# A change to a kernel

A Trainium2 kernel in Tile. Each change is traced through the code before it is run; then its result is given, and at the end why.

## The inputs

From the reference program:

~~~python
D_MODEL = 1024
BATCH = 1
SEQ = 256
DEPTH = 2
GRID_W = 64
CTX_LEN = 256
CHUNK = 128
EPS = 1e-6
ROPE_THETA = 10000.0
N_MOD = 9
A_WIDTH = D_MODEL // 2
A_GROUPS = 8
A_GROUP_DIM = A_WIDTH // A_GROUPS
ATT_HEADS = 8
ATT_KV_HEADS = 2
ATT_GROUP = ATT_HEADS // ATT_KV_HEADS
ATT_HEAD_DIM = (D_MODEL // 2) // ATT_HEADS
ATT_Q = ATT_HEADS * ATT_HEAD_DIM
ATT_KV = ATT_KV_HEADS * ATT_HEAD_DIM
EVEN_IN = 2 * A_WIDTH + ATT_Q + 2 * ATT_KV
EVEN_CAT = A_WIDTH + ATT_Q
ML_HEADS = 8
ML_QK_DIM = (D_MODEL // 2) // ML_HEADS
ML_V_DIM = D_MODEL // ML_HEADS
ML_QK = ML_HEADS * ML_QK_DIM
ML_V = ML_HEADS * ML_V_DIM
CONV_WIDTH = 3
ODD_IN = 2 * ML_QK + 2 * ML_V + 4 * ML_HEADS
FFN_HIDDEN = ((8 * D_MODEL // 3 + 127) // 128) * 128
N_EVEN = (DEPTH + 1) // 2
N_ODD = DEPTH // 2
kernel_name = "hybrid_gmlp_gqa_mlstm_dit_trunk"
_drawn_inputs = setup_inputs
def setup_inputs(seed: int = 0) -> dict:
    key = jax.random.key(seed)
    ks = jax.random.split(key, 24)
    def nrm(k, shape, scale=1.0):
        return jax.random.normal(k, shape, jnp.float32) * scale
    d, f = D_MODEL, FFN_HIDDEN
    gi = nrm(ks[18], (N_ODD, 2, ML_HEADS), 0.1)
    gf = jnp.linspace(3.0, 6.0, ML_HEADS, dtype=jnp.float32) + nrm(ks[19], (N_ODD, 2, ML_HEADS), 0.1)
    ml_gate_b = jnp.stack([gi[:, 0], gf[:, 0], gi[:, 1], gf[:, 1]], axis=1).reshape(N_ODD, 4 * ML_HEADS)
    return {
        "x": nrm(ks[0], (BATCH, SEQ, d)),
        "c": nrm(ks[1], (BATCH, d)),
        "ctx": nrm(ks[2], (BATCH, CTX_LEN, d)),
        "c_ctx": nrm(ks[3], (d,)),
        "mod_w": nrm(ks[4], (DEPTH, d, N_MOD * d), 0.5 * d ** -0.5),
        "mod_b": nrm(ks[5], (DEPTH, N_MOD * d), 0.1),
        "norm_g": 1.0 + nrm(ks[6], (DEPTH, 3, d), 0.1),
        "ffn_w13": nrm(ks[7], (DEPTH, 2, d, 2 * f), d ** -0.5),
        "ffn_w2": nrm(ks[8], (DEPTH, 2, f, d), f ** -0.5),
        "ab_w_in": nrm(ks[9], (N_EVEN, d, EVEN_IN), d ** -0.5),
        "ab_gate_norm_g": 1.0 + nrm(ks[10], (N_EVEN, A_WIDTH), 0.1),
        "ab_spatial_w": nrm(ks[11], (N_EVEN, A_GROUPS, CHUNK, CHUNK), CHUNK ** -0.5),
        "ab_spatial_b": 1.0 + nrm(ks[12], (N_EVEN, A_GROUPS, CHUNK), 0.1),
        "ab_q_norm_g": 1.0 + nrm(ks[13], (N_EVEN, ATT_HEAD_DIM), 0.1),
        "ab_k_norm_g": 1.0 + nrm(ks[14], (N_EVEN, ATT_HEAD_DIM), 0.1),
        "ab_w_out": nrm(ks[15], (N_EVEN, EVEN_CAT, d), EVEN_CAT ** -0.5),
        "ml_w_in": nrm(ks[16], (N_ODD, d, ODD_IN), d ** -0.5),
        "ml_conv_w": nrm(ks[17], (N_ODD, CONV_WIDTH, 2 * ML_QK), CONV_WIDTH ** -0.5),
        "ml_gate_b": ml_gate_b,
        "ml_out_norm_g": 1.0 + nrm(ks[20], (N_ODD, ML_V), 0.1),
        "ml_w_out": nrm(ks[21], (N_ODD, ML_V, d), ML_V ** -0.5),
        "final_norm_g": 1.0 + nrm(ks[22], (d,), 0.1),
    }
def setup_inputs(seed=0):
    import zlib
    import numpy as np
    out = dict(_drawn_inputs(seed))
    spreads = {}
    factors = {'ab_gate_norm_g': 3.298,
     'ab_spatial_b': 3.44,
     'ab_q_norm_g': 8.0,
     'ab_k_norm_g': 8.0,
     'ml_out_norm_g': 3.347}
    for name, (base, spread) in spreads.items():
        noise = np.random.default_rng([zlib.crc32(name.encode()), seed]).standard_normal(out[name].shape)
        drawn = base * np.exp(spread * noise) if base else spread * noise
        out[name] = jnp.asarray(drawn.astype(out[name].dtype))
    for name, factor in factors.items():
        out[name] = (out[name] * factor).astype(out[name].dtype)
    return out
~~~

## The kernel

This version passes the check below. Parts that the changes do not touch are left out, as marked.

~~~python
from contextlib import ExitStack
import concourse.bass as bass
import concourse.tile as tile
from concourse import mybir
from concourse.masks import make_identity
from concourse._compat import with_exitstack
F32 = mybir.dt.float32
F32R = mybir.dt.float32r
AF = mybir.ActivationFunctionType
ALU = mybir.AluOpType
AX = mybir.AxisListType
PSUM = bass.MemoryType.PSUM
P = 128
D = 1024
KD = D // P
T = 512
HT = 256
FH = 2816
KF = FH // P
# ... lines 20 to 27 stand in the diff
AHEAD = 2
OUT_STEPS = {6: 2, 7: 2, 8: 2}
@with_exitstack
def tile_trunk(
    ctx: ExitStack,
# ... lines 33 to 37 left out
    mod_w: bass.AP,
# ... lines 39 to 57 left out
):
    nc = tc.nc
    act = nc.scalar
    dve = nc.vector
    pool = nc.gpsimd
    pe = nc.tensor
# ... lines 64 to 70 stand in the diff
    def bank(name="ps"):
        return mm.tile([P, 512], F32, tag="mm", name=name)
    def abank(name="pa"):
        return aux.tile([P, 512], F32, tag="aux", name=name)
    def wraw(src, k0, nk, c0, ncol, p=None):
        raw = (p or rawp).tile([P, 2048], F32, tag="raw", name="raw", bufs=7 if p else 4)
        v = raw[:, : nk * ncol].rearrange("p (k c) -> p k c", c=ncol)
        nc.sync.dma_start(
            out=v,
# ... lines 80 to 88 stand in the diff
        dve.tensor_tensor(lo, view, hi.bitcast(F32), op=ALU.subtract)
        return hi, lo
    def mm3(ps, ah, al, bh, bl, start, stop):
        pe.matmul(ps, ah, bh, start=start, stop=False)
        pe.matmul(ps, ah, bl, start=False, stop=False)
        pe.matmul(ps, al, bh, start=False, stop=stop)
    def tr(out_ps, in_sb, n=P):
        pe.transpose(out_ps, in_sb, ident[:n, :n])
    def rstd_of(dst, src, scale):
        n = dst.shape[-1]
        dve.tensor_scalar(dst, src, scale, EPS, op0=ALU.mult, op1=ALU.add)
# ... lines 100 to 110 left out
    xin = xstack.enter_context(tc.tile_pool(name="xin", bufs=4))
    hT = const.tile([P, KD, T], F32, name="hT")
    def load_x(t):
        src = x[0] if t < 2 else cx[0]
# ... lines 115 to 117 left out
    def load_mod(k):
        raw = xin.tile([P, KD, 2, P], F32, tag="raw", name="mod0", bufs=7)
# ... lines 120 to 130 left out
    rows = xin.tile([84, P], F32, tag="rows", name="rows", bufs=1)
# ... lines 132 to 134 left out
    nc.sync.dma_start(out=rows[80:84], in_=gate_g[0].rearrange("(r p) -> r p", p=P))
    brs = []
    for l in range(2):
        br = xin.tile([72, P], F32, tag="brows", name="brows", bufs=2)
# ... lines 139 to 145 stand in the diff
        sq = xin.tile([P, D], F32, tag="raw", name="sq", bufs=7)
        act.activation(sq, xt, AF.Square, accum_out=stat[:, t : t + 1])
        for g in range(2):
            pt = bank("xT_ps")
            for j in range(4):
                k = g * 4 + j
                tr(pt[:, j * P : (j + 1) * P], xt[:, k * P : (k + 1) * P])
            dve.tensor_copy(
                hT[:, g * 4 : (g + 1) * 4, t * P : (t + 1) * P],
                pt.rearrange("p (j t) -> p j t", j=4),
            )
# ... lines 157 to 164 stand in the diff
    convw = cols[:, 56:80].rearrange("p (j r) -> p j r", j=3)
    gateg = cols[:, 80:84]
    modb = const.tile([P, 2, 72], F32, name="modb")
    def columns():
        ps = abank("cols_ps")
        tr(ps[:, :84], rows, 84)
        for l in range(2):
            tr(ps[:, 128 + l * 72 : 200 + l * 72], brs[l], 72)
        dve.tensor_copy(cols, ps[:, :84])
        dve.tensor_copy(modb, ps[:, 128:272].rearrange("p (l r) -> p l r", l=2))
    modT = [const.tile([P, 72, 2], F32, name=f"modT{l}") for l in range(2)]
    def mod_round(k, raw):
        ps = abank("mod_ps")
        for i in range(4):
            for j in range(4):
# ... lines 180 to 186 stand in the diff
                    tile_position=(0, 32 * j),
# ... lines 188 to 194 stand in the diff
        part = tmp.tile([P, 2, 2], F32, tag="mod_part", name="mod_part")
        pv = pt[:, :P].rearrange("p (k v c) -> p k v c", k=2, v=2)[:, :, :, 0:2]
        bb = modb[:, 0, k : 2 * KD : KD].unsqueeze(2).to_broadcast([P, 2, 2])
        dve.tensor_tensor(part, pv[:, 0], bb, op=ALU.add)
        dve.tensor_tensor(modT[0][:, k : 2 * KD : KD, :], pv[:, 1], part, op=ALU.add)
    filler = []
    group = {}
    current = [None]
    turn = [None]
# ... lines 204 to 226 stand in the diff
                onehot[:, MAXG - 1 - m : MAXG + 31 - m],
                acc[:, v, hf * 256 : (hf + 1) * 256],
                start=(m == 0),
                stop=(m == n - 1),
                tile_position=(0, 32 * j),
# ... lines 232 to 243 stand in the diff
                pt[:, :256].rearrange("p (b v h i) -> p v i h b", b=2, v=2, h=2)[:, v, :n],
# ... lines 245 to 250 stand in the diff
                if current[0] is None:
                    if not filler or filler[0] > until[0]:
                        return
                    turn[0] = filler.pop(0)
                    current[0] = mod_round_dve(*turn[0], hidp[0])
                with tc.high_priority(offset=LEAD):
                    done = next(current[0], "end") == "end"
                if done:
                    current[0] = None
                    if n == 1 and not more:
                        return
                    continue
# ... lines 263 to 268 stand in the diff
                break
            fill(1)
        return modT[l][:, v * 8 : (v + 1) * 8, :]
    def new_z(n=T):
        return tuple(zp.tile([P, KD, T + 2], F32R, tag=tag, name=tag)[:, :, :n] for tag in ("zhi", "zlo"))
    def stats_from(acc, half):
        part, last = acc["sum"], acc["last"][half]
        st = abank("st_ps")
        for t in range(2):
            c0 = half * HT + t * P
            pe.matmul(st[:, t : t + 1], part[:, c0 : c0 + P], ones[:, 0:1], start=True, stop=False)
# ... lines 280 to 282 left out
    def poke():
        if pend:
            pend.pop(0)()
    def settle():
        while pend:
            poke()
# ... lines 289 to 299 left out
    def norm_z(l, i, half, bc, A, ks, z):
        B = mvec(l, 3 * i)
        sl = slice(half * HT, (half + 1) * HT)
        for k in ks:
            t = tmp.tile([P, HT], F32, tag="nt", name="nt", bufs=3)
            dve.scalar_tensor_tensor(
                t, hT[:, k, sl], A[:, k, half : half + 1], bc[:, :HT], op0=ALU.mult, op1=ALU.mult
            )
            act.activation(z[0][:, k, sl], t, AF.Identity, bias=B[:, k, half : half + 1])
            dve.scalar_tensor_tensor(
                z[1][:, k, sl],
                t,
                B[:, k, half : half + 1],
                z[0][:, k, sl].bitcast(F32),
                op0=ALU.add,
                op1=ALU.subtract,
# ... lines 316 to 326 stand in the diff
    def new_A(l, i):
        A = tmp.tile([P, KD, 2], F32, tag="normA", name="normA")
        norm_A(A, l, i, slice(0, KD))
        return A
    def resid(acc, d, ps, c0, n, gate):
        for half in range(2):
            a, b = max(c0, half * HT), min(c0 + n, (half + 1) * HT)
            if a >= b:
                continue
            dve.scalar_tensor_tensor(
                hT[:, d, a:b],
                ps[:, a - c0 : b - c0],
                gate[:, d, half : half + 1],
                hT[:, d, a:b],
# ... lines 341 to 355 stand in the diff
        return {"sum": tmp.tile([P, T], F32, tag="acc", name="acc", bufs=1), "last": {}}
    class Next:
        def __init__(self, l, i, halves=2):
            self.l, self.i, self.halves = l, i, halves
            self.z = None
        def prep(self):
            if self.z is None:
                self.z = new_z(T if self.halves == 2 else T + 2)
                self.A = new_A(self.l, self.i)
        def feature(self, d):
            if self.halves == 2:
                return
            if self.z is None:
                self.prep()
                B = mvec(self.l, 3 * self.i)[:, :, 0:1].to_broadcast([P, KD, 2])
# ... lines 371 to 378 left out
        def half(self, acc, half):
            if half >= self.halves:
                return
            self.prep()
            got = {}
            def stats():
                got["rs"] = rstd(stats_from(acc, half))
            def scale():
                bc = spread(got["rs"])
                if self.halves == 1:
                    self.bc = hidp[0].tile([P, HT], F32, name="bcs")
                    act.copy(self.bc, bc[:, :HT])
                norm_z(self.l, self.i, half, bc, self.A, range(KD), self.z)
            pend.extend([stats, scale])
    class Final:
        def __init__(self):
            self.hg = None
            self.ps = {}
# ... lines 397 to 401 left out
        def turn(self, hf):
            for t in range(2):
                pt = abank("out_ps")
# ... lines 405 to 418 left out
    def ffn(l, i, z, N, parts, nxt, fill13=0, fill2=0, first=None, raw=None, final=None):
        acc = new_acc()
        nf = [0.0]
        def tick(n):
            nf[0] += n
            while nf[0] >= 1.0:
                nf[0] -= 1.0
                fill(1)
        with tc.tile_pool(name=f"hid{l}{i}", bufs=1) as hp:
            hidp[0] = hp
# ... lines 429 to 435 stand in the diff
                dve.tensor_tensor(hl[:, f], sil[:, :N], hh[:, f].bitcast(F32), op=ALU.subtract)
            def hidden_raw(f, pg, pu):
                col = hp.tile([P, 2], F32, tag="col", name="col", bufs=2)
                gu = hp.tile([P, 2, HT], F32, tag="gu", name="gu", bufs=2)
# ... lines 440 to 446 stand in the diff
                dve.tensor_tensor(hl[:, f], sil[:, :HT], hh[:, f].bitcast(F32), op=ALU.subtract)
            for cc in range(KF // 2):
                if cc == 0 and first is not None:
                    for j in range(2):
                        hidden(j, first[0][2 * j], first[0][2 * j + 1])
                    continue
                if cc == 1 and first is not None:
                    rg, ru = first[1]
                    hidden(2, first[0][4], first[0][5])
                else:
                    rg = wraw(w13[l, i], 0, KD, cc * 256, 256)
                    ru = wraw(w13[l, i], 0, KD, FH + cc * 256, 256)
                if cc == 0:
                    ws = [wsplit(r[:, :, j * P : (j + 1) * P], KD, P) for j in range(2) for r in (rg, ru)]
                    pss = [bank() for _ in range(4)]
                    if raw is not None:
                        order = [(a, k) for k in range(6) for a in (0, 1)]
# ... lines 464 to 475 left out
                    for n, (c0, c1) in enumerate(parts):
                        ko = KD if n < len(parts) - 1 else KD // 2
                        order = [(a, k) for k in range(ko) for a in range(4)]
# ... lines 479 to 490 left out
                else:
                    for j in range(2):
                        if cc == 1 and j == 0 and first is not None:
                            continue
                        pss = []
                        for r in (rg, ru):
                            wh, wl = wsplit(r[:, :, j * P : (j + 1) * P], KD, P)
                            ps = abank("ps") if raw is not None and cc == 1 else bank()
                            for k in range(KD):
                                mm3(ps[:, :N], wh[:, k], wl[:, k], z[0][:, k, :N], z[1][:, k, :N], k == 0, k == KD - 1)
                            pss.append(ps)
# ... lines 502 to 508 stand in the diff
                    pss = [bank() for _ in range(2)]
                    for k0, nk in ((0, 8), (8, 7), (15, 7)):
                        if final is not None and last and k0 == 15:
                            final.turn(0)
                        r = wraw(w2[l, i], k0, nk, dp * 256, 256)
                        for j in range(2):
                            wh, wl = wsplit(r[:, :, j * P : (j + 1) * P], nk, P)
                            for k in range(nk):
                                kk = k0 + k
                                if half == 1 and j == 0 and kk in (2, 6):
                                    poke()
# ... lines 520 to 523 left out
                        if not last:
                            tick(fill2)
                        elif half == 0 and k0 == 0:
                            while current[0] is not None or (until[0] == (0, 17) and filler and filler[0] <= until[0]):
                                fill(1, more=False)
                    for j in range(2):
                        resid(acc, dp * 2 + j, pss[j][:, c0:c1], c0, c1 - c0, gate)
                        if final is not None:
                            final.feature(dp * 2 + j)
                    if last and nxt is not None:
# ... lines 534 to 539 stand in the diff
    def fm_body(ws, z, N, consume, between=None):
        for j in range(2):
            wh, wl = ws[j]
            ps = bank()
            for k in range(KD):
                mm3(ps[:, :N], wh[:, k], wl[:, k], z[0][:, k, :N], z[1][:, k, :N], k == 0, k == KD - 1)
                if k == 3 and N == T:
                    yield
                if k == 3 and between is not None:
# ... lines 549 to 554 left out
    def tm_tile(ws, t, z, consume, between=None):
        ps = bank()
        o = ps[:, :256]
        sl = slice(t * P, (t + 1) * P)
        for k in range(KD):
            wh, wl = ws[k // 4]
# ... lines 561 to 572 left out
        ws = chunks[0][0]()
        for n, (_, body) in enumerate(chunks):
# ... lines 575 to 579 left out
        acc = new_acc()
# ... lines 581 to 613 left out
    def even_mixer(l, z, em, nxt):
        W = ab_w_in[0]
# ... lines 616 to 690 left out
            ks = em.tile([P, 2 * P], F32, tag="ks", name="ks", bufs=3)
# ... lines 692 to 717 left out
        for n, _ in enumerate(tm_body(wkv, z, use_kv)):
# ... lines 719 to 725 left out
        for g in range(8):
            nc.sync.dma_start(
                out=bbc[64 * (g % 2) : 64 * (g % 2) + 64, g // 2, :],
                in_=sp_b[0, g].partition_broadcast(64),
# ... lines 730 to 736 stand in the diff
                tr(pt[:, g * P : (g + 1) * P], wr[:, g])
            act.copy(wsT[:, 4 * g2 : 4 * g2 + 4, :], pt.rearrange("p (g s) -> p g s", g=4))
# ... lines 739 to 745 stand in the diff
            act.activation(w, w, AF.Tanh, scale=0.7978845608028654)
            dve.scalar_tensor_tensor(dst, w, 1.0, ps, op0=ALU.add, op1=ALU.mult)
        def use_v(cv):
            def f(t, ps):
                vt = em.tile([P, 256], F32, tag="vt", name="vt", bufs=2)
                gelu2(vt, ps, 256)
                sq = em.tile([P, 256], F32, tag="qsq", name="vsq", bufs=2)
                act.activation(sq, vt, AF.Square)
                rs = em.tile([P, 8], F32, tag="qrs", name="vrs", bufs=3)
                dve.tensor_reduce(rs[:, :4], sq.rearrange("p (h d) -> p h d", d=HD), axis=AX.X, op=ALU.add)
                dve.tensor_scalar(rs[:, :4], rs[:, :4], 1.0 / HD, 4.0 * EPS, op0=ALU.mult, op1=ALU.add)
# ... lines 757 to 764 left out
        def gate_pair(i):
            ps = bank("sT_ps")
            for n in range(4):
                for w in range(2):
                    g = 2 * i + w
                    pe.matmul(
                        ps[64 * w : 64 * w + 64, n * P : (n + 1) * P],
                        vn[n][:, g * HD : (g + 1) * HD],
                        wsT[:, g],
# ... lines 774 to 780 stand in the diff
                gateg[:, i : i + 1],
                bbc[:, i].unsqueeze(1).to_broadcast([P, 4, P]),
                op0=ALU.mult,
                op1=ALU.add,
            )
            dve.scalar_tensor_tensor(at, at, 0.5, us[i // 2][:, i % 2], op0=ALU.mult, op1=ALU.mult)
            act.copy(cath[:, i], at)
            pool.tensor_tensor(catl[:, i], at, cath[:, i].bitcast(F32), op=ALU.subtract)
        def v_part(cv):
            return (lambda: tm_weights(W, 512 + cv * 256)) if cv else (lambda: wv0), lambda ws: tm_body(ws, z, use_v(cv))
# ... lines 791 to 802 left out
        def att_score(n):
            t, p = units[n]
            key0, nkt = keys(t)
            nk = nkt * P
# ... lines 807 to 825 left out
                pr = em.tile([P, 512], F32, tag="pr", name="pr", bufs=4)
# ... lines 827 to 874 left out
            raw = rawp.tile([P, 2048], F32, tag="raw", name="raw")
# ... lines 876 to 896 left out
        for _ in og_:
            pass
    def odd_mixer(l, z, om, nxt):
        W = ml_w_in[0]
# ... lines 901 to 920 left out
        gw = rawp.tile([P, 2048], F32, tag="raw", name="gw")
# ... lines 922 to 933 left out
        wh, wl = wsplit(gwv, KD, P)
# ... lines 935 to 962 left out
        LI = om.tile([64, T], F32, tag="gt", name="LI", bufs=7)
# ... lines 964 to 980 left out
        cc = LI
        dve.tensor_tensor(cc, LI, bcum, op=ALU.subtract)
# ... lines 983 to 1015 left out
        for i, (src, off) in enumerate(((fl, 0), (NM, HT), (aj, 0))):
# ... lines 1017 to 1214 left out
        for _ in range(OUT_STEPS[8]):
            next(og_)
        readout(7)
        for _ in og_:
# ... lines 1219 to 1223 left out
    A = tmp.tile([P, KD, 2], F32, tag="normA", name="normA")
# ... lines 1225 to 1231 left out
    scale_of(1)
    columns()
    wcol = (0, FH, 256, FH + 256)
    where = ((0, 0), (1, 0), (0, P), (1, P), (2, 0), (3, 0))
    wraws = [rawp.tile([P, 2048], F32, tag="raw", name="raw0", bufs=4).rearrange("p (k c) -> p k c", c=256) for _ in wcol]
# ... lines 1237 to 1243 stand in the diff
                for tg in ("whi", "wlo")
            ]
        )
    def load_w(i, ks, cs):
        nc.sync.dma_start(
            out=wraws[i][:, ks, cs],
            in_=w13[0, 0][ks.start * P : ks.stop * P, wcol[i] + cs.start : wcol[i] + cs.stop].rearrange("(k p) c -> p k c", p=P),
        )
    def step(a, k):
        mm3(first[a], wsp[a][0][:, k], wsp[a][1][:, k], z[0][:, k], z[1][:, k], k == 0, k == KD - 1)
    def mod_part(k):
        if k not in mods:
            mods[k] = load_mod(k)
        if k % 2 == 0:
            ks = slice(k, k + 2)
# ... lines 1259 to 1262 left out
        for half in range(2):
            norm_z(0, 0, half, bcs[half], A, range(k, k + 1), z)
        if k % 2 == 0:
            for a, (i, o) in enumerate(where):
                src = wraws[i][:, ks, o : o + P]
# ... lines 1268 to 1271 left out
    for k in range(KD):
        if k + AHEAD < KD:
            mod_part(k + AHEAD)
        order = [(a, k) for a in range(6)] if k < 6 else [(a, kk) for a in range(6) for kk in (6, 7)] if k == 7 else []
        for a, kk in order:
            step(a, kk)
    for i in (2, 3):
        load_w(i, slice(0, KD), slice(P, 256))
# ... lines 1280 to 1289 stand in the diff
        even_mixer(0, z, em, nxt)
# ... lines 1291 to 1301 stand in the diff
        odd_mixer(1, z, om, nxt)
    ffn(1, 1, nxt.z, HT, [(0, HT)], None, raw=nxt, final=Final())
ML_V = 128
def _rope_tables():
    import numpy as np
    axis = HD // 2
    inv = (10000.0 ** (-np.arange(0, axis, 2, dtype=np.float32) / np.float32(axis))).astype(np.float32)
# ... lines 1309 to 1321 left out
def kernel(**inputs):
# ... lines 1323 to 1331 left out
    for name, a in vals.items():
        arrays[f"in_{name}_dram"] = a
        args.append(nc.dram_tensor(f"in_{name}_dram", a.shape, _mybir.dt.from_np(a.dtype), kind="ExternalInput").ap())
    for i, (shape, dtype) in enumerate(_OUTS):
        dt = _mybir.dt.from_np(_np.dtype(dtype))
        args.append(nc.dram_tensor(f"out_{i}_dram", shape, dt, kind="ExternalOutput").ap())
# ... lines 1338 to 1341 left out
~~~

## The check

Each version is built for the chip and then run in the instruction-level simulator with its race detector on. The run must end, and the outputs must be finite and agree with the reference within bounds. A version can fail by a data race, a semaphore race, a deadlock, NaN or inf, wrong values, a read of memory that it has not written, or a refusal by the build. The simulator fills memory that was never written with NaN and refuses most reads of bytes that still belong to an earlier tile. Tile gives a tile its slot at its first write; tiles of one tag take their slots in the order in which the code first writes them, while other ready work may be reordered; a deadlock over slots is found when the kernel is built. The race detector takes semaphore waits and drains, with what follows from them, as order. Queue order serves between TensorE's matmuls and transposes, except in the row-tile case below; on another engine it does not order a compute instruction's write after an earlier compute instruction's read, whatever the distance. It also counts as data races, when nothing orders them, two engines on one PSUM bank and 32-partition quadrant, reads included; two matmuls from different row tiles of one tiling mode into one bank and quadrant; and two Pool instructions in which different Q7 cores both read or both write the same 16 partitions, the cores being counted from each operand's start partition. A wait on an engine's compute instruction covers its earlier compute instructions. Most reads of SBUF or PSUM bytes last written under another tensor's name are refused, padding included.

## Change 1, to the kernel above

~~~diff
--- before.py
+++ after.py
@@ -20,8 +20,14 @@
 EPS = 1e-6
 HD = 64
 LEAD = 60
-FILL = ((4, 4), (3, 3.5), (3, 3.5))
-GROUPS = (((4, 6), (6, 10), (10, 18)), ((0, 4), (4, 6), (6, 18)))
+FILL = ((3, 2.5, 2), (3, 2.5, 2), (3, 2.5, 2))
+GROUPS = (((6, 10), (10, 12), (16, 18)), ((0, 4), (4, 6), (6, 10), (10, 18)))
+LATROUND = (1, 10)
+DIRECT = ((4, 5), (12, 13, 14, 15))
+SOFF = 6
+NWH = 4
+NSIL = 3
+CHUNKS = ((0, 12), (12, 22))
 MAXG = 12
 POKES = (1, 3)
 RAWPOKES = (8, 16)
@@ -64,7 +70,7 @@
     const = ctx.enter_context(tc.tile_pool(name="const", bufs=1))
     zp = ctx.enter_context(tc.tile_pool(name="zp", bufs=1))
     rawp = ctx.enter_context(tc.tile_pool(name="rawp", bufs=4))
-    whp = ctx.enter_context(tc.tile_pool(name="whp", bufs=4))
+    whp = ctx.enter_context(tc.tile_pool(name="whp", bufs=NWH))
     tmp = ctx.enter_context(tc.tile_pool(name="tmp", bufs=2))
     mm = ctx.enter_context(tc.tile_pool(name="mm", bufs=4, space=PSUM))
     aux = ctx.enter_context(tc.tile_pool(name="aux", bufs=4, space=PSUM))
@@ -80,9 +86,12 @@
             in_=src[k0 * P : (k0 + nk) * P, c0 : c0 + ncol].rearrange("(k p) c -> p k c", p=P),
         )
         return v
-    def wsplit(view, a, b):
-        hi_t = whp.tile([P, 1024], F32R, tag="whi", name="whi")
-        lo_t = whp.tile([P, 1024], F32R, tag="wlo", name="wlo")
+    turns = [0]
+    def wsplit(view, a, b, more=None):
+        turns[0] += 1
+        own = more is not None and turns[0] % (NWH + 1) == 0
+        wp, tags = (more, ("xhi", "xlo")) if own else (whp, ("whi", "wlo"))
+        hi_t, lo_t = (wp.tile([P, 1024], F32R, tag=tg, name=tg, bufs=1 if own else NWH) for tg in tags)
         hi = hi_t[:, : a * b].rearrange("p (a b) -> p a b", b=b)
         lo = lo_t[:, : a * b].rearrange("p (a b) -> p a b", b=b)
         act.copy(hi, view)
@@ -139,7 +148,7 @@
         nc.sync.dma_start(out=br, in_=mod_b[l].rearrange("(r p) -> r p", p=P))
         brs.append(br)
     stat = const.tile([P, 4], F32, name="stat")
-    s_st = const.tile([P, KD, 32], F32, name="s_st")
+    s_st = const.tile([P, KD, SOFF + 32], F32, name="s_st")
     dve.memset(s_st, 0.0)
     def token_tile(t):
         xt = xts[t]
@@ -157,8 +166,8 @@
     def silu_c():
         ps = abank("c_ps")
         tr(ps[:, :16], crow, 16)
-        act.activation(s_st[:, :, 0], ps[:, 0:8], AF.Silu)
-        act.activation(s_st[:, :, 1], ps[:, 8:16], AF.Silu)
+        act.activation(s_st[:, :, SOFF], ps[:, 0:8], AF.Silu)
+        act.activation(s_st[:, :, SOFF + 1], ps[:, 8:16], AF.Silu)
     cols = const.tile([P, 84], F32, name="cols")
     ng = cols[:, 0:48].rearrange("p (l i r) -> p l i r", l=2, i=3)
     fing = cols[:, 48:56]
@@ -180,7 +189,7 @@
                 kh, v = j // 2, j % 2
                 pe.matmul(
                     ps[32 * j : 32 * (j + 1), :P],
-                    s_st[:, kh * 4 + i, :],
+                    s_st[:, kh * 4 + i, SOFF:],
                     raw[:, kh * 4 + i, v, :],
                     start=(i == 0),
                     stop=(i == 3),
@@ -188,7 +197,7 @@
                 )
         return ps
     def mod_out(k, ps):
-        sb = tmp.tile([P, P], F32, tag="mod_sb", name="mod_sb", bufs=1)
+        sb = xin.tile([P, P], F32, tag="mod_sb", name="mod_sb", bufs=1)
         act.copy(sb, ps[:, :P])
         pt = abank("modT_ps")
         tr(pt[:, :P], sb)
@@ -204,23 +213,25 @@
     hidp = [None]
     until = [(1, 17)]
     def mod_round_dve(l, r, hp):
+        nv = 1 if (l, r) >= LATROUND else 2
         acc = hp.tile([P, 2, 512], F32, tag="mod_acc", name="mod_acc", bufs=1)
         for kh in range(2):
             raw = wraw(mod_w[l], 4 * kh, 4, r * 512, 512)
             for k in range(4):
-                for v in range(2):
-                    s1 = s_st[:, 4 * kh + k, v : v + 1]
+                for v in range(nv):
+                    s1 = s_st[:, 4 * kh + k, SOFF + v : SOFF + v + 1]
                     if kh == 0 and k == 0:
                         dve.tensor_scalar(acc[:, v], raw[:, k], s1, None, op0=ALU.mult)
                     else:
                         dve.scalar_tensor_tensor(acc[:, v], raw[:, k], s1, acc[:, v], op0=ALU.mult, op1=ALU.add)
-                yield
+                    if nv == 2 and v == 1 or nv == 1 and k % 2 == 1:
+                        yield
         r0, n = next((a, b - a) for a, b in GROUPS[l] if a <= r < b)
         m = r - r0
         if m == 0:
             group["ps"] = abank("mod_ps")
         ps = group["ps"]
-        for j in range(4):
+        for j in range(2 * nv):
             v, hf = j // 2, j % 2
             pe.matmul(
                 ps[32 * j : 32 * (j + 1), :256],
@@ -232,12 +243,13 @@
             )
         if m < n - 1:
             return
-        sb = tmp.tile([P, T], F32, tag="sil", name="mod_sb2", bufs=3)
-        act.copy(sb[:, :256], ps[:, :256])
+        w = 64 * nv
+        sb = tmp.tile([P, T], F32, tag="sil", name="mod_sb2", bufs=NSIL)
+        act.copy(sb[:w, :256], ps[:w, :256])
         pt = abank("modT_ps")
         for b in range(2):
-            tr(pt[:, b * P : (b + 1) * P], sb[:, b * P : (b + 1) * P])
-        for v in range(2):
+            tr(pt[:, b * P : b * P + w], sb[:w, b * P : (b + 1) * P], w)
+        for v in range(nv):
             o = slice(4 * r0, 4 * (r0 + n))
             dve.tensor_tensor(
                 modT[l][:, o, v].rearrange("p (i h b) -> p i h b", h=2, b=2),
@@ -245,6 +257,38 @@
                 modb[:, l, o].rearrange("p (i h b) -> p i h b", h=2, b=2),
                 op=ALU.add,
             )
+    def mod_direct(l, rounds):
+        n = len(rounds)
+        ps = abank("mdir_ps")
+        for m, r in enumerate(rounds):
+            raws = [wraw(mod_w[l], 4 * kh, 4, r * 512, 512) for kh in range(2)]
+            for i in range(2):
+                for j in range(4):
+                    k = 2 * j + i
+                    pe.matmul(
+                        ps[32 * j : 32 * (j + 1), :],
+                        s_st[:, k, SOFF - 2 * m : SOFF + 32 - 2 * m],
+                        raws[k // 4][:, k % 4],
+                        start=(m == 0 and i == 0),
+                        stop=(m == n - 1 and i == 1),
+                        tile_position=(0, 32 * j),
+                    )
+        sb = tmp.tile([P, T], F32, tag="sil", name="mdir_sb", bufs=NSIL)
+        act.copy(sb, ps)
+        pt = abank("mdirT_ps")
+        for b in range(4):
+            tr(pt[:, b * P : (b + 1) * P], sb[:, b * P : (b + 1) * P])
+        red = hidp[0].tile([P, 4, 2 * len(DIRECT[1])], F32, tag="mod_red", name="mod_red", bufs=1)[:, :, : 2 * n]
+        dve.tensor_reduce(
+            red, pt.rearrange("p (b j c) -> p b c j", b=4, j=4)[:, :, : 2 * n], axis=AX.X, op=ALU.add
+        )
+        o = slice(4 * rounds[0], 4 * (rounds[0] + n))
+        dve.tensor_tensor(
+            modT[l][:, o].rearrange("p (m b) v -> p m b v", b=4),
+            red.rearrange("p b (m v) -> p m b v", v=2),
+            modb[:, l, o].rearrange("p (m b) -> p m b", b=4).unsqueeze(3).to_broadcast([P, n, 4, 2]),
+            op=ALU.add,
+        )
     def fill(n=1, more=True):
         for _ in range(n):
             while True:
@@ -263,6 +307,8 @@
                 break
     def mvec(l, v):
         end = next((b for a, b in GROUPS[l] if a <= 2 * v + 1 < b), 0) - 1
+        if end < 0:
+            return modT[l][:, v * 8 : (v + 1) * 8, :]
         while current[0] is not None or filler:
             nxt_round = turn[0] if current[0] is not None else filler[0]
             if nxt_round > (l, end):
@@ -316,11 +362,12 @@
             )
     def norm_A(A, l, i, ks):
         n = ks.stop - ks.start
+        nv = 1 if (l, 2 * (3 * i + 1)) >= LATROUND else 2
         dve.scalar_tensor_tensor(
-            A[:, ks],
-            mvec(l, 3 * i + 1)[:, ks],
+            A[:, ks, :nv],
+            mvec(l, 3 * i + 1)[:, ks, :nv],
             1.0,
-            ng[:, l, i, ks].unsqueeze(2).to_broadcast([P, n, 2]),
+            ng[:, l, i, ks].unsqueeze(2).to_broadcast([P, n, nv]),
             op0=ALU.add,
             op1=ALU.mult,
         )
@@ -341,15 +388,17 @@
                 op0=ALU.mult,
                 op1=ALU.add,
             )
+        if acc is None:
+            return
         part = acc["sum"]
         if d == 0:
             act.activation(part[:, c0 : c0 + n], hT[:, d, c0 : c0 + n], AF.Square)
         elif d < KD - 1:
-            sq = tmp.tile([P, T], F32, tag="sil", name="sq", bufs=3)
+            sq = tmp.tile([P, T], F32, tag="sil", name="sq", bufs=NSIL)
             act.activation(sq[:, :n], hT[:, d, c0 : c0 + n], AF.Square)
             dve.tensor_tensor(part[:, c0 : c0 + n], part[:, c0 : c0 + n], sq[:, :n], op=ALU.add)
         else:
-            sq = tmp.tile([P, HT], F32, tag="sil", name="sqlast", bufs=3)
+            sq = tmp.tile([P, HT], F32, tag="sil", name="sqlast", bufs=NSIL)
             act.activation(sq[:, :n], hT[:, d, c0 : c0 + n], AF.Square)
             acc["last"][c0 // HT] = sq
     def new_acc():
@@ -429,7 +478,7 @@
             hh = hp.tile([P, KF, N], F32R, name="hh")
             hl = hp.tile([P, KF, N], F32R, name="hl")
             def hidden(f, pg, pu):
-                sil = tmp.tile([P, T], F32, tag="sil", name="sil", bufs=3)
+                sil = tmp.tile([P, T], F32, tag="sil", name="sil", bufs=NSIL)
                 act.activation(sil[:, :N], pg[:, :N], AF.Silu)
                 dve.tensor_tensor(sil[:, :N], sil[:, :N], pu[:, :N], op=ALU.mult)
                 act.copy(hh[:, f], sil[:, :N])
@@ -440,7 +489,7 @@
                 for n, ps in enumerate((pg, pu)):
                     dve.tensor_copy(col[:, n : n + 1], ps[:, HT : HT + 1])
                     dve.tensor_tensor(gu[:, n], ps[:, :HT], raw.bc, op=ALU.mult)
-                sil = tmp.tile([P, T], F32, tag="sil", name="sil", bufs=3)
+                sil = tmp.tile([P, T], F32, tag="sil", name="sil", bufs=NSIL)
                 act.activation(sil[:, :HT], gu[:, 0], AF.Silu, bias=col[:, 0:1])
                 dve.scalar_tensor_tensor(sil[:, :HT], gu[:, 1], col[:, 1:2], sil[:, :HT], op0=ALU.add, op1=ALU.mult)
                 act.copy(hh[:, f], sil[:, :HT])
@@ -502,7 +551,7 @@
                         hidden(cc * 2 + j, *pss)
                         tick(fill13)
             gate = tmp.tile([P, KD, 2], F32, tag="gate", name="gate")
-            dve.tensor_scalar(gate, mvec(l, 2 + 6 * i), 0.5, None, op0=ALU.mult)
+            dve.tensor_scalar(gate[:, :, 0:1], mvec(l, 2 + 6 * i)[:, :, 0:1], 0.5, None, op0=ALU.mult)
             for dp in range(KD // 2):
                 last = dp == KD // 2 - 1
                 for half, (c0, c1) in enumerate([(0, HT), (HT, T)] if last and N == T else [(0, N)]):
@@ -534,6 +583,260 @@
                         nxt.half(acc, half)
             if final is not None:
                 final.finish(acc)
+    def ffn512(l, i, z, nxt, rates, first=None, direct=None):
+        acc = new_acc()
+        nf = [0.0]
+        W = w13[l, i]
+        def tick(n):
+            nf[0] += n
+            while nf[0] >= 1.0:
+                nf[0] -= 1.0
+                fill(1)
+        with tc.tile_pool(name=f"hid{l}{i}", bufs=1) as hp:
+            hidp[0] = hp
+            nh = max(b - a for a, b in CHUNKS)
+            hh = hp.tile([P, nh, T], F32R, name="hh")
+            hl = hp.tile([P, nh, T], F32R, name="hl")
+            lat, ctx = slice(0, HT), slice(HT, T)
+            lo4, hi4 = slice(0, 4), slice(4, 8)
+            B = {"B11": (lo4, lat), "B21": (hi4, lat), "B22": (hi4, ctx), "T1": (lo4, ctx)}
+            mov = {n: (z[0][:, ks, ts], z[1][:, ks, ts]) for n, (ks, ts) in B.items()}
+            for n in ("T2", "T3", "T4"):
+                mov[n] = tuple(hp.tile([P, 4, HT], F32R, name=f"{n}{p}") for p in "hl")
+            zf = {}
+            def split_to(dst, src):
+                act.copy(dst[0], src)
+                dve.tensor_tensor(dst[1], src, dst[0].bitcast(F32), op=ALU.subtract)
+            def combos_lat():
+                t = rawp.tile([P, 2, 4, HT], F32, tag="raw", name="zlat", bufs=4)
+                for n, ks in enumerate((lo4, hi4)):
+                    dve.tensor_tensor(t[:, n], z[0][:, ks, lat].bitcast(F32), z[1][:, ks, lat].bitcast(F32), op=ALU.add)
+                zf["lat"] = t
+            def combos_ctx():
+                t = rawp.tile([P, 2, 4, HT], F32, tag="raw", name="zctx", bufs=4)
+                for n, ks in enumerate((lo4, hi4)):
+                    dve.tensor_tensor(t[:, n], z[0][:, ks, ctx].bitcast(F32), z[1][:, ks, ctx].bitcast(F32), op=ALU.add)
+                b11, b21 = (zf["lat"][:, n] for n in range(2))
+                b12, b22 = (t[:, n] for n in range(2))
+                dve.tensor_tensor(b11, b11, b12, op=ALU.subtract)
+                dve.tensor_tensor(b12, b22, b12, op=ALU.subtract)
+                dve.tensor_tensor(b22, b22, b11, op=ALU.add)
+                act.mul(mov["T2"][0], b22, -1.0)
+                dve.scalar_tensor_tensor(
+                    mov["T2"][1].rearrange("p k t -> p (k t)"),
+                    b22.rearrange("p k t -> p (k t)"),
+                    -1.0,
+                    mov["T2"][0].bitcast(F32).rearrange("p k t -> p (k t)"),
+                    op0=ALU.mult,
+                    op1=ALU.subtract,
+                )
+                split_to(mov["T3"], b12)
+                dve.tensor_tensor(b21, b22, b21, op=ALU.subtract)
+                split_to(mov["T4"], b21)
+                zf["T1"] = b11
+            def combos_last():
+                split_to(mov["T1"], zf["T1"])
+            def src(cc, u, kh):
+                c0 = u * FH + cc * 256
+                return W[kh * 512 : (kh + 1) * 512, c0 : c0 + 256].rearrange("(k p) c -> p k c", p=P)
+            class Pair:
+                def __init__(self, cc):
+                    self.cc = cc
+                    self.w = {}
+                    r = rawp.tile([P, 2048], F32, tag="raw", name="rsum", bufs=4)
+                    self.x, self.y = (r[:, n * 1024 : (n + 1) * 1024].rearrange("p (k c) -> p k c", c=256) for n in range(2))
+                    nc.sync.dma_start(out=self.x, in_=src(cc, 0, 0))
+                    nc.sync.dma_start(out=self.y, in_=src(cc, 1, 0))
+                    self.add(self.y, 1, 1)
+                def plain(self):
+                    r = rawp.tile([P, 2048], F32, tag="raw", name="rpl", bufs=4)
+                    self.a2, self.g2 = (r[:, n * 1024 : (n + 1) * 1024].rearrange("p (k c) -> p k c", c=256) for n in range(2))
+                    nc.sync.dma_start(out=self.a2, in_=src(self.cc, 0, 1))
+                    nc.sync.dma_start(out=self.g2, in_=src(self.cc, 1, 1))
+                def add(self, t, u, kh):
+                    pool.dma_start(out=t, in_=src(self.cc, u, kh), accum_op=ALU.add)
+                def split(self, n):
+                    view = {"a1": self.x, "S3": self.x, "S2": self.x, "S4": self.x, "S1": self.y}.get(n)
+                    if view is None:
+                        view = self.a2 if n == "a2" else self.g2
+                    self.w[n] = wsplit(view, 4, 256, hp)
+                    nxt_add = {"a1": (1, 0), "S3": (1, 1), "S2": (0, 1)}.get(n)
+                    if nxt_add:
+                        self.add(self.x, *nxt_add)
+            def product(ps, w, m, fresh):
+                wh, wl = w
+                mh, ml = mov[m]
+                for j in range(2):
+                    cs = slice(j * P, (j + 1) * P)
+                    o = ps[:, j * HT : (j + 1) * HT]
+                    for k in range(4):
+                        for n, (a, b) in enumerate(((wh, mh), (wh, ml), (wl, mh))):
+                            pe.matmul(
+                                o,
+                                a[:, k, cs],
+                                b[:, k],
+                                start=fresh and j == 0 and k == 0 and n == 0,
+                                stop=j == 1 and k == 3 and n == 2,
+                                skip_group_check=True,
+                            )
+            def store(f, n, h, ts):
+                h3 = h.rearrange("p (j t) -> p j t", j=n)
+                act.copy(hh[:, f : f + n, ts], h3)
+                dve.tensor_tensor(hl[:, f : f + n, ts], h3, hh[:, f : f + n, ts].bitcast(F32), op=ALU.subtract)
+            def sil_tile(name):
+                return hp.tile([P, T], F32, tag="sl", name=name, bufs=4)
+            def pair_products(pr, nx, f):
+                a, b, c = bank("pa"), bank("pb"), abank("pc")
+                w = pr.w
+                pr.split("S1")
+                product(a, w["a1"], "B11", True)
+                s1 = sil_tile("s1")
+                act.copy(s1, a)
+                pr.split("a2")
+                product(b, w["S2"], "T2", True)
+                dve.tensor_tensor(s1, s1, b, op=ALU.add)
+                if nx:
+                    nx.split("a1")
+                product(c, w["S1"], "T1", True)
+                pr.split("g2")
+                product(b, w["S3"], "T3", True)
+                s7 = sil_tile("s7")
+                dve.tensor_tensor(s7, s1, b, op=ALU.add)
+                dve.tensor_tensor(s7, s7, c, op=ALU.add)
+                if nx:
+                    nx.split("S3")
+                product(a, w["a2"], "B21", False)
+                act.activation(s7, s7, AF.Silu, scale=-1.0)
+                pr.split("S4")
+                product(b, w["g2"], "T4", False)
+                s4 = sil_tile("s4")
+                dve.tensor_tensor(s4, s1, b, op=ALU.add)
+                act.activation(s4, s4, AF.Silu, scale=-1.0)
+                if nx:
+                    nx.split("S2")
+                product(c, w["S4"], "B22", False)
+                dve.tensor_tensor(s4, s4, a, op=ALU.mult)
+                store(f, 2, s4, lat)
+                dve.tensor_tensor(s1, s1, c, op=ALU.add)
+                dve.tensor_tensor(s7, s7, s1, op=ALU.mult)
+                store(f, 2, s7, ctx)
+            def begin(pr):
+                pr.split("a1")
+                pr.split("S3")
+                pr.plain()
+                pr.split("S2")
+            def hidden(f, pg, pu):
+                sil = sil_tile("sil")
+                act.activation(sil, pg, AF.Silu)
+                dve.tensor_tensor(sil, sil, pu, op=ALU.mult)
+                store(f, 1, sil, slice(0, T))
+            def whole_tile(f, rg, ru, j):
+                pss = []
+                for r in (rg, ru):
+                    wh, wl = wsplit(r[:, :, j * P : (j + 1) * P], KD, P)
+                    ps = bank()
+                    for k in range(KD):
+                        mm3(ps, wh[:, k], wl[:, k], z[0][:, k, :T], z[1][:, k, :T], k == 0, k == KD - 1)
+                    pss.append(ps)
+                hidden(f, *pss)
+            def load_cc(cc):
+                return wraw(W, 0, KD, cc * 256, 256), wraw(W, 0, KD, FH + cc * 256, 256)
+            if first is not None:
+                for j in range(3):
+                    hidden(j, first[0][2 * j], first[0][2 * j + 1])
+                whole_tile(3, *first[1], 1)
+                combos_lat()
+                combos_ctx()
+                rg, ru = load_cc(2)
+                cc = 3
+                pr = Pair(cc)
+                for j in range(2):
+                    if j == 1:
+                        pr.split("a1")
+                    whole_tile(4 + j, rg, ru, j)
+                    tick(rates[0])
+                combos_last()
+                pr.split("S3")
+                pr.plain()
+                pr.split("S2")
+            else:
+                rg, ru = load_cc(0)
+                ws = [wsplit(r[:, :, j * P : (j + 1) * P], KD, P) for j in range(2) for r in (rg, ru)]
+                pss = [bank() for _ in range(4)]
+                cc = 1
+                for n, ts in enumerate((lat, ctx)):
+                    ko = KD if n == 0 else KD // 2
+                    order = [(a, k) for k in range(ko) for a in range(4)]
+                    order += [(a, k) for a in range(4) for k in range(ko, KD)]
+                    if n == 0:
+                        combos_lat()
+                    else:
+                        settle()
+                        combos_ctx()
+                        pr = Pair(cc)
+                    for a, k in order:
+                        if a == 0 and k in POKES:
+                            poke()
+                        mm3(pss[a][:, ts], ws[a][0][:, k], ws[a][1][:, k], z[0][:, k, ts], z[1][:, k, ts], k == 0, k == KD - 1)
+                combos_last()
+                begin(pr)
+                for j in range(2):
+                    hidden(j, pss[2 * j], pss[2 * j + 1])
+            gate = tmp.tile([P, KD, 2], F32, tag="gate", name="gate")
+            for ch, (f0, f1) in enumerate(CHUNKS):
+                while cc * 2 < f1:
+                    more = (cc + 1) * 2 < KF
+                    nx = Pair(cc + 1) if more else None
+                    pair_products(pr, nx, cc * 2 - f0)
+                    if more:
+                        nx.plain()
+                    pr = nx
+                    cc += 1
+                    tick(rates[1])
+                if direct is not None:
+                    mod_direct(l, direct[ch])
+                if ch == 0:
+                    dve.tensor_scalar(gate, mvec(l, 2 + 6 * i), 0.5, None, op0=ALU.mult)
+                nk = f1 - f0
+                blocks = [(k, min(4, nk - k)) for k in range(0, nk, 4)]
+                for dp in range(KD // 2):
+                    last = ch == len(CHUNKS) - 1 and dp == KD // 2 - 1
+                    def load_block(k0, n):
+                        r = rawp.tile([P, 2048], F32, tag="raw", name="raw2", bufs=4)[:, : n * 256]
+                        v = r.rearrange("p (k c) -> p k c", c=256)
+                        nc.sync.dma_start(
+                            out=v,
+                            in_=w2[l, i][(f0 + k0) * P : (f0 + k0 + n) * P, dp * 256 : (dp + 1) * 256].rearrange(
+                                "(k p) c -> p k c", p=P
+                            ),
+                        )
+                        return wsplit(v, n, 256, hp)
+                    pss = [bank() for _ in range(2)]
+                    kept = {}
+                    for half, ts in enumerate((lat, ctx) if last else (slice(0, T),)):
+                        for k0, n in blocks:
+                            if k0 not in kept:
+                                kept[k0] = load_block(k0, n)
+                            wh, wl = kept[k0]
+                            for j in range(2):
+                                cs = slice(j * P, (j + 1) * P)
+                                for k in range(n):
+                                    kk = k0 + k
+                                    if half == 1 and j == 0 and kk in (2, 6):
+                                        poke()
+                                    mm3(
+                                        pss[j][:, ts], wh[:, k, cs], wl[:, k, cs],
+                                        hh[:, kk, ts], hl[:, kk, ts], kk == 0, kk == nk - 1,
+                                    )
+                            if not last:
+                                tick(rates[2] * n / 4)
+                            elif half == 0 and k0 == 0:
+                                while current[0] is not None or (until[0] == (0, 17) and filler and filler[0] <= until[0]):
+                                    fill(1, more=False)
+                        for j in range(2):
+                            resid(acc if ch else None, dp * 2 + j, pss[j][:, ts], ts.start, ts.stop - ts.start, gate)
+                        if last:
+                            nxt.half(acc, half)
     def fm_weights(src, c0):
         r = wraw(src, 0, KD, c0, 256)
         return [wsplit(r[:, :, j * P : (j + 1) * P], KD, P) for j in range(2)]
@@ -730,7 +1033,7 @@
             )
         wsT = em.tile([P, 8, P], F32, name="wsT")
         for g2 in range(2):
-            wr = tmp.tile([P, T], F32, tag="sil", name="wr", bufs=3).rearrange("p (g s) -> p g s", g=4)
+            wr = tmp.tile([P, T], F32, tag="sil", name="wr", bufs=NSIL).rearrange("p (g s) -> p g s", g=4)
             nc.sync.dma_start(out=wr, in_=sp_w[0, 4 * g2 : 4 * g2 + 4].rearrange("g t s -> t g s"))
             pt = abank("wsT_ps")
             for g in range(4):
@@ -739,7 +1042,7 @@
         vn = [em.tile([P, 512], F32, tag="qs", name=f"vn{t}", bufs=4) for t in range(4)]
         us = {}
         def gelu2(dst, ps, n):
-            w = tmp.tile([P, T], F32, tag="sil", name="gl", bufs=3)[:, :n]
+            w = tmp.tile([P, T], F32, tag="sil", name="gl", bufs=NSIL)[:, :n]
             act.activation(w, ps, AF.Square)
             dve.tensor_scalar(w, w, 0.044715, 1.0, op0=ALU.mult, op1=ALU.add)
             dve.tensor_tensor(w, w, ps, op=ALU.mult)
@@ -774,7 +1077,7 @@
                         start=True,
                         stop=True,
                     )
-            at = tmp.tile([P, T], F32, tag="sil", name="at", bufs=3)
+            at = tmp.tile([P, T], F32, tag="sil", name="at", bufs=NSIL)
             dve.scalar_tensor_tensor(
                 at.rearrange("p (n t) -> p n t", n=4),
                 ps.rearrange("p (n t) -> p n t", n=4),
@@ -1237,7 +1540,7 @@
     first = [bank() for _ in range(4)] + [abank() for _ in range(2)]
     wsp = []
     for a in range(6):
-        wp, nb = (whp, 4) if a < 4 else (xin, 2)
+        wp, nb = (whp, NWH) if a < 4 else (xin, 2)
         wsp.append(
             [
                 wp.tile([P, 1024], F32R, tag=tg, name=tg, bufs=nb).rearrange("p (k c) -> p k c", c=P)
@@ -1280,10 +1583,10 @@
     first = (first, wraws[2:])
     xstack.close()
     HALVES = [(0, HT), (HT, T)]
-    filler.extend([(0, r) for r in range(4, 18)] + [(1, r) for r in range(18)])
+    filler.extend([(0, r) for r in range(6, 18) if r not in DIRECT[1]] + [(1, r) for r in range(18)])
     nxt = Next(0, 1)
     until[0] = (0, 17)
-    ffn(0, 0, z, T, [(0, T)], nxt, fill13=FILL[0][0], fill2=FILL[0][1], first=first)
+    ffn512(0, 0, z, nxt, FILL[0], first=first, direct=DIRECT)
     z = nxt.z
     nxt = Next(0, 2)
     with tc.tile_pool(name="em", bufs=1) as em:
@@ -1291,11 +1594,11 @@
     z = nxt.z
     nxt = Next(1, 0)
     until[0] = (1, 17)
-    ffn(0, 1, z, T, HALVES, nxt, fill13=FILL[1][0], fill2=FILL[1][1])
+    ffn512(0, 1, z, nxt, FILL[1])
     z = nxt.z
     nxt = Next(1, 1)
     until[0] = (1, 17)
-    ffn(1, 0, z, T, HALVES, nxt, fill13=FILL[2][0], fill2=FILL[2][1])
+    ffn512(1, 0, z, nxt, FILL[2])
     z = nxt.z
     nxt = Next(1, 2, 1)
     with tc.tile_pool(name="om", bufs=1) as om:
~~~

### Trace

1. Hunks in order.
- Constants: FILL, GROUPS, LATROUND, DIRECT, SOFF=6, NWH=4, NSIL=3, CHUNKS=((0,12),(12,22)).
- `wsplit`: a counter `turns`; every fifth call, if it is given `more`, takes tags xhi/xlo (bufs=1) from that pool, else whi/wlo (bufs=4).
- `s_st` widens to 38 columns; silu_c and mod rounds shift by SOFF; `mod_sb` moves to xin.
- `mod_round_dve`: nv=1 from round (1,10) on.
- `mod_direct`: new, aux banks, raw tag, sil tag, `mod_red`.
- `mvec` early return; `norm_A` nv; `resid` with acc None; `gate` narrowed in the old ffn.
- `ffn512`: new, a seven-product 2x2 scheme with F32R products, chunked hidden storage, accumulating Pool DMAs, in-place reuse of z.
- Renamed bufs; filler list; three calls changed.

2. Mod rounds of layer 0. The filler gives 6..11, 16, 17; direct gives 4, 5 and 12..15; the setup gives 0..3. GROUPS[0] covers (6,10), (10,12), (16,18). `mvec(0, 2)` needs rounds 4 and 5, has no group, and returns early. Who wrote them? `mod_direct(l, direct[ch])` runs with ch=0 just before `gate`. Rounds 12..15 serve v=6 and 7, first used for the second FFN. Complete.

3. `mod_direct` arithmetic. Window `SOFF - 2 * m : SOFF + 32 - 2 * m`: m=0 gives 6:38, m=3 gives 0:32, so the values land in rows 2m+v. k=2j+i covers 0..7. Four column tiles of 32 share one bank on disjoint quadrants with one row tile; the Trainium skill's PSUM page treats groups in different quadrants as independent. After the transposes, columns are b*128+32j+c, and the reduction runs over j. Output index 4m+b matches `o`. Correct.

4. nv=1. Rounds (1,10)..(1,17) write partitions 0..63, the copy takes `sb[:w]`, and the transposes write 64 columns per b. The read with v=0 takes columns b*128 + 0..63. `norm_A` for l=1, i=2 uses 14 >= 10, so nv=1. For i=1 it uses 8, so nv=2, and rounds 8 and 9 do have v=1. The gate of the odd mixer is in left-out lines; nothing is concluded there.

5. Seven-product algebra. With lat as the first token block: `b11` becomes B11-B12, `b12` becomes B22-B12, `b22` becomes B22+B11-B12, and T2 is its negative; T4 is B22+B11-B12-B21. x goes through A11, +A21, +A22, +A12; y is A21+A22. So s1 = A11·B11 - (A11+A21+A22)(B22+B11-B12). Bank a ends as A11·B11 + A12·B21, the u=0 column block on lat. s1 + b ends as minus the u=1 block on lat; s7 is minus u=1 on ctx; s1 + c is u=0 on ctx. The products are consistent.

6. Which half gets Silu? `act.activation(s4, s4, AF.Silu, scale=-1.0)` gives silu(u1), and `dve.tensor_tensor(s4, s4, a, op=ALU.mult)` multiplies by u0. The ordinary path `hidden(f, pg, pu)` applies Silu to pg, loaded from column `cc * 256`, which is u=0. `src` has `c0 = u * FH + cc * 256`, so x really is u=0. For pairs the hidden value is silu(u1)·u0 instead of silu(u0)·u1. If the kernel ran, tiles 6..21 of the first FFN would be wrong. This is a value fault, met only at run time.

7. PSUM bits in `product`. Only the first matmul of j=0 has start; j=1 finds clear bits and overwrites. The False products add onto set bits. Bank b is restarted after s1 read it. Sound.

8. Raw slots (4). Before the pairs: zlat, rg, ru, Pair(3) are four; zctx has been released. A filler raw waits for rg/ru, whose splits do not need it. In the w2 phase Pair(6) holds two (x/y and a2/g2), leaving two, and `mod_direct` needs two. A suspended filler's remaining reads are ready work and can run, so this one is not a cycle.

9. Weight slots. Count `turns` in `ffn512(0, 0, ...)`; printed setup fills wsp without `wsplit`, though some setup lines are left out.
- `whole_tile(3)`: 1, 2. `whole_tile(4)`: 3, 4. `pr.split("a1")`: 5, own. `whole_tile(5)`: 6, 7. S3: 8. S2: 9.
- A pair makes seven in the order S1, a2, next a1, g2, next S3, S4, next S2. cc=3: 10..16. cc=4: 17..23. cc=5: 24..30.
- Turn 10 (S1) wants xhi held by a1 of turn 5; a1's product needs nothing of S1, so it clears. Turns 15, 20, 25 clear the same way, each earlier owner being used by a product that does not need the newcomer.

10. Turn 30 is Pair(6)'s S2: `more` is true at cc=5 (12 < 22), so `nx.split("S2")` runs and 30 % 5 == 0 puts it in xhi/xlo. Its only reader is `product(b, w["S2"], "T2", True)` for cc=6. When is that traced? The loop `while cc * 2 < f1` stops at cc=6 for f1=12, so it is in chunk 1, after all of chunk 0's w2 work.

11. Chunk 0's w2: blocks (0,4), (4,4), (8,4), each `wsplit(v, n, 256, hp)`. dp=0 takes 31, 32, 33. dp=1 takes 34, 35, 36, and turn 35 is own. dp=2 takes 37..39; dp=3 takes 40..42, with 40 own. Turn 35's first write into xhi waits for turn 30's tile to be released, hence for the S2 product of cc=6.

12. Can that product be moved ahead? It writes bank b, tag mm. First writes of one tag keep code order, and the pss of dp=3 comes before. The first matmul into those pss reads block 40, an xhi tile first written after turn 35's. So: turn 35 waits on the S2 product; the product waits on dp=3's banks; these wait on turn 40; turn 40 waits on turn 35. Nothing in reordering breaks this. a1 (26) and S3 (28) sit in whp and leave two slots, so whp alone would not have stuck.

13. Does another count save it? Only calls to `wsplit` move the counter; `mod_direct` and the fillers make none. The cycle is closed on the printed lines.

14. Remaining places. The accumulating DMAs go through Pool, which the DMA page requires, and Tile orders them against the splits. T1 overwrites z's low ctx part after tile 5 read it. Pokes at kk 2 and 6 are both inside nk=10.

15. Weighing: two faults. The slot cycle over xhi/xlo is found while building; the swapped Silu would give wrong values only in a run. The first met should be the deadlock. What remains open is an unseen `wsplit` call that shifts the count, in which case wrong values would be the outcome.

Verdict before the run: it deadlocks (chance of passing: 3 in 100).

### Result

The version deadlocked.

~~~text
DeadlockException: Deadlock detected!
Tile xhi_1904 (needed by I-1906, InstTensorCopy from kernel.py::97) is waiting for a slot of tag 'xhi' (without tag= or offset=, a tile's tag is its name) of pool 'hid00' (bufs=1); all of that tag's slots are held by xhi_1668.
Tile raw_2137 (needed by I-2138, InstDMACopy from kernel.py::84) is waiting for a slot of tag 'raw' (without tag= or offset=, a tile's tag is its name) of pool 'rawp' (bufs=4); all of that tag's slots are held by raw2_1902, raw2_2093, rpl_1704, rsum_1481.
If the tiles on a line above must be live at the same time, raise bufs= for their tag or give some of them another tag.
  line 1641, in kernel: with _tile.TileContext(nc) as tc:
~~~

## Trying a fix

Steps 10 to 13 found it: `xhi_1668` is turn 30's S2, `xhi_1904` turn 35's w2 block, so `raw2_1902` stays unsplit and `raw_2137` waits behind it. Chunk 0's blocks must leave that slot alone. Step 6's swapped Silu needs swapped column halves.

~~~diff
--- before.py
+++ after.py
@@ -638,5 +638,5 @@
                 split_to(mov["T1"], zf["T1"])
             def src(cc, u, kh):
-                c0 = u * FH + cc * 256
+                c0 = (1 - u) * FH + cc * 256
                 return W[kh * 512 : (kh + 1) * 512, c0 : c0 + 256].rearrange("(k p) c -> p k c", p=P)
             class Pair:
@@ -811,5 +811,5 @@
                             ),
                         )
-                        return wsplit(v, n, 256, hp)
+                        return wsplit(v, n, 256, hp if ch else None)
                     pss = [bank() for _ in range(2)]
                     kept = {}
~~~

At most a1, S3 and S2 of `Pair(6)` wait across chunk 0's w2 work, so `whp` keeps at least one of four slots for blocks. Turn 45 next wants xhi, after S2's product. With the halves exchanged, Silu meets the gate columns. A pass is likelier than not; left-out readers of unwritten second columns, or a later slot wait, remain the risk. Chance of passing: 66 in 100.

The patched version was refused by the build.

~~~text
ValueError: This dma_start needs 65 read and 33 write descriptors per DMA engine (16 in use): one per contiguous run of the last dimension (two reads per run, because it accumulates), plus one for the semaphore. On the nc.gpsimd queue each engine's descriptor ring holds 63 (dynamic_dma_scratch_size / 16 - 1). Split it into several dma_starts, or make the runs longer. Too many descriptors (out, then in_) for APs rsum_843 and in_ffn_w13_dram with shapes [128, 4, 256] and [128, 4, 256]; aps [[2048, 128], [256, 4], [1, 256]] and [[5632, 128], [720896, 4], [1, 256]]
  Generated at kernel.py:657
  line 1641, in kernel: with _tile.TileContext(nc) as tc:
~~~

### A second try, on top of the first

The slot deadlock no longer shows; a build limit that it hid does. `add` issues one accumulating `pool.dma_start` over `rsum_843`, shape [128, 4, 256]. Sixteen engines take 8 partitions each, hence 8 x 4 = 32 runs; accumulation reads twice per run, so 64 reads plus one semaphore descriptor make the message's 65, and 33 writes, against a ring of 63. The change set this off by accumulating four k blocks in one DMA. Each DMA has to carry fewer runs. Two blocks per DMA give 32 + 1 = 33 reads and 17 writes, and the two write disjoint bytes, so nothing needs ordering between them. Accumulation must stay on the Pool queue, so the split belongs in `add`, which serves every accumulating load; the `nc.sync` loads beside it do not accumulate.

~~~diff
--- before.py
+++ after.py
@@ -655,5 +655,6 @@
                     nc.sync.dma_start(out=self.g2, in_=src(self.cc, 1, 1))
                 def add(self, t, u, kh):
-                    pool.dma_start(out=t, in_=src(self.cc, u, kh), accum_op=ALU.add)
+                    for h in (0, 2):
+                        pool.dma_start(out=t[:, h : h + 2], in_=src(self.cc, u, kh)[:, h : h + 2], accum_op=ALU.add)
                 def split(self, n):
                     view = {"a1": self.x, "S3": self.x, "S2": self.x, "S4": self.x, "S1": self.y}.get(n)
~~~

Each half needs 33 read descriptors, below 63, and all four k blocks are still added once, so the sums stay whole and each split still waits for both halves. The number of Pool DMAs doubles; a limit on descriptors in flight could matter. The exchanged Silu halves have not yet run, and left-out readers of the narrowed vectors remain unseen, so a pass is only moderately likely. Chance of passing: 66 in 100.

The patched version passed the check.

The run bears out the three hunks together: it built, ended and agreed with the reference. It was not run on a chip, and no run tested the Silu hunk alone. The patch cures the slot cycle and the descriptor refusal. It gives up the fifth split slot for chunk 0's w2 blocks; chunk 1 keeps it. The first try states turns 30, 35 and 45 as fact, though step 9's starting count rests partly on left-out lines.

## Why change 1 failed

A tile of a `bufs=1` tag gets its slot only after its predecessor's last reader, and first writes of one tag keep code order; the check text and the message give this. Before the change `wsplit` used only four-slot whi/wlo, and in the printed lines of `ffn` no split weight waited across w2 work.

The descriptor fault's rule comes from the refusal: a DMA on the Pool queue needs one descriptor per contiguous run, two on the read side if it accumulates, plus one for the semaphore, and each engine's read and write descriptors must fit its ring. The algebra checks of the trace cannot show this. The wrong Silu half follows the ordinary path's rule: Silu belongs to the column block at `cc * 256`, and the products put it on their second row.

On a chip. The build stops while the instructions are being ordered, so no program exists and nothing reaches a chip.

The trace in hindsight. Steps 9 to 12 decided it and hold: the calls were counted to 30, 35 and 40, and the ring was closed through the banks of dp=3. Step 8's view that the raw slots form no cycle of their own fits the message.

Step 14 asked of the accumulating DMAs only their queue and their order. It did not count descriptors, so the build refusal that the deadlock hid was missed, and step 15's tally of two faults was one short. Step 15's other outcome is wrong for the same reason: a shifted count that missed the slot cycle would have met this refusal, not wrong values.

Step 6's fault is real in the code, but no run met it by itself. The patched version puts Silu on the gate columns.

Step 9 rested on left-out setup lines for its starting count, and step 2 for rounds 0 to 3. Step 13's sentence that the cycle is closed on the printed lines therefore says more than they show. The result fits that count, though the message does not number the calls.

To carry over. When a modulo counter picks the pool for a split, number the calls across the loop boundary. For any tile in a one-slot tag whose reader comes in the next phase, check whether a call in between asks for the same tag and whether that reader's PSUM bank queues behind it. For a DMA on the Pool queue, count the runs per engine, two reads each if it accumulates, plus one descriptor for the semaphore, against the ring.
